# Expert loop: VectorE step reordered so index and one-hot work precede output evacuation, with a matching TensorE wait

A Trainium2 kernel in raw Bass, reviewed for correctness before it was run.

## The reference

~~~python
import math
import jax, jax.numpy as jnp
from jax import lax
import numpy as np
D_MODEL = 1024
BATCH = 1
SEQ = 512
DEPTH = 1
DEC_BATCH = 8
DEC_SEQ = 8
PAST_LEN = 4096
PAGE_SIZE = 128
PLE_DIM = 256
MIX_WIDTH = D_MODEL
MLSTM_WIDTH = MIX_WIDTH // 2
MLSTM_HEADS = 4
MLSTM_DH = MLSTM_WIDTH // MLSTM_HEADS
MLSTM_CHUNK = 64
POOL_WIDTH = MIX_WIDTH - MLSTM_WIDTH
POOL_WINDOWS = (2, 4, 8, 16)
POOL_GROUPS = len(POOL_WINDOWS)
POOL_GDIM = POOL_WIDTH // POOL_GROUPS
POOL_BUF = max(POOL_WINDOWS) - 1
IN_COLS = 4 * MLSTM_WIDTH + 2 * MLSTM_HEADS + POOL_WIDTH
N_EXPERTS = 64
TOP_K = 8
N_EXPERT_GROUPS = 8
TOPK_GROUPS = 4
EXPERT_FF = 256
SHARED_FF = 256
ROUTED_SCALE = 2.5
MOE_BLOCK = 1024
NORM_EPS = 1e-6
kernel_name = "hymba_mlstm_pool_moe_ple_step"
def _rmsnorm(x, g):
    xf = x.astype(jnp.float32)
    y = xf * lax.rsqrt(jnp.mean(xf * xf, axis=-1, keepdims=True) + NORM_EPS)
    return (y * g.astype(jnp.float32)).astype(x.dtype)
def _mlstm(q, k, v, i_pre, log_f, C0, n0, m0):
    B, H, T, DH = q.shape
    L = math.gcd(T, MLSTM_CHUNK)
    NC = T // L
    chunk4 = lambda t: t.reshape(B, H, NC, L, DH).transpose(2, 0, 1, 3, 4)
    chunk3 = lambda t: t.reshape(B, H, NC, L).transpose(2, 0, 1, 3)
    causal = jnp.tril(jnp.ones((L, L), dtype=bool))
    def step(carry, xs):
        C, n, m = carry
        qc, kc, vc, ic, fc = xs
        b = jnp.cumsum(fc, axis=-1)
        d = b[..., :, None] - b[..., None, :] + ic[..., None, :]
        d = jnp.where(causal, d, -jnp.inf)
        inter = b + m[..., None]
        m_t = jnp.maximum(inter, jnp.max(d, axis=-1))
        w_inter = jnp.exp(inter - m_t)
        s = jnp.einsum('bhtd,bhsd->bhts', qc, kc) * jnp.exp(d - m_t[..., None])
        num = w_inter[..., None] * jnp.einsum('bhtd,bhde->bhte', qc, C) + jnp.einsum('bhts,bhse->bhte', s, vc)
        nq = w_inter * jnp.einsum('bhtd,bhd->bht', qc, n) + jnp.sum(s, axis=-1)
        h = num / jnp.maximum(jnp.abs(nq), jnp.exp(-m_t))[..., None]
        b_last = b[..., -1]
        ls = b_last[..., None] - b + ic
        m_new = jnp.maximum(b_last + m, jnp.max(ls, axis=-1))
        fw = jnp.exp(b_last + m - m_new)
        iw = jnp.exp(ls - m_new[..., None])
        C_new = fw[..., None, None] * C + jnp.einsum('bhs,bhsd,bhse->bhde', iw, kc, vc)
        n_new = fw[..., None] * n + jnp.einsum('bhs,bhsd->bhd', iw, kc)
        return (C_new, n_new, m_new), h
    (C, n, m), hs = lax.scan(step, (C0, n0, m0),
                             (chunk4(q), chunk4(k), chunk4(v), chunk3(i_pre), chunk3(log_f)))
    h = hs.transpose(1, 0, 3, 2, 4).reshape(B, T, H, DH)
    return h, C, n, m
def _pool_mixer(u, buf, start_pos, w_pool, pool_scale):
    B, T, C = u.shape
    R = POOL_BUF
    ext = jnp.concatenate([buf, u], axis=1)
    cs = jnp.concatenate([jnp.zeros((B, 1, C), jnp.float32), jnp.cumsum(ext, axis=1)], axis=1)
    pos = start_pos + jnp.arange(T, dtype=jnp.int32)
    outs = []
    for g, w in enumerate(POOL_WINDOWS):
        sl = slice(g * POOL_GDIM, (g + 1) * POOL_GDIM)
        win_sum = cs[:, R + 1:R + 1 + T, sl] - cs[:, R + 1 - w:R + 1 - w + T, sl]
        cnt = jnp.minimum(pos + 1, w).astype(jnp.float32)
        outs.append(win_sum / cnt[None, :, None] - u[..., sl])
    pooled = jnp.stack(outs, axis=2)
    mixed = jnp.einsum('btgc,gcd->btgd', pooled, w_pool.astype(jnp.float32)).reshape(B, T, C)
    return mixed * pool_scale.astype(jnp.float32), ext[:, -R:]
def _moe(x, router_w, router_bias, ex_w1, ex_w3, ex_w2, sh_w1, sh_w3, sh_w2):
    N, D = x.shape
    E, G = N_EXPERTS, N_EXPERT_GROUPS
    scores = jax.nn.sigmoid(jnp.einsum('nd,de->ne', x.astype(jnp.float32), router_w.astype(jnp.float32)))
    biased = scores + router_bias.astype(jnp.float32)
    group_score = jnp.sum(lax.top_k(biased.reshape(N, G, E // G), 2)[0], axis=-1)
    _, gidx = lax.top_k(group_score, TOPK_GROUPS)
    gmask = jnp.sum(jax.nn.one_hot(gidx, G, dtype=jnp.float32), axis=1)
    emask = jnp.repeat(gmask, E // G, axis=1)
    _, eidx = lax.top_k(jnp.where(emask > 0, biased, -jnp.inf), TOP_K)
    sel = jnp.take_along_axis(scores, eidx, axis=-1)
    wts = sel / jnp.sum(sel, axis=-1, keepdims=True) * ROUTED_SCALE
    gates = jnp.sum(jax.nn.one_hot(eidx, E, dtype=jnp.float32) * wts[..., None], axis=1).astype(x.dtype)
    blk = math.gcd(N, MOE_BLOCK)
    def block(args):
        xb, gb = args
        hb = jax.nn.silu(jnp.einsum('nd,edf->nef', xb, ex_w1)) * jnp.einsum('nd,edf->nef', xb, ex_w3)
        return jnp.einsum('nef,efd->nd', hb * gb[..., None], ex_w2)
    routed = lax.map(block, (x.reshape(N // blk, blk, D), gates.reshape(N // blk, blk, E))).reshape(N, D)
    shared = jnp.einsum('nf,fd->nd', jax.nn.silu(x @ sh_w1) * (x @ sh_w3), sh_w2)
    return routed + shared
def _layer(x, p, C0, n0, m0, buf0, start_pos, norm_mix_g, w_in, b_igate, b_fgate, head_norm_g,
           w_pool, pool_scale, w_out, norm_ffn_g, router_w, router_bias, ex_w1, ex_w3, ex_w2,
           sh_w1, sh_w3, sh_w2, norm_ple_g, w_ple_gate, w_ple_proj):
    B, T, _ = x.shape
    H, DH, W = MLSTM_HEADS, MLSTM_DH, MLSTM_WIDTH
    f32 = jnp.float32
    h = _rmsnorm(x, norm_mix_g)
    z = jnp.einsum('btd,dc->btc', h, w_in).astype(f32)
    q, k, v, o = (z[..., i * W:(i + 1) * W] for i in range(4))
    g0 = 4 * W
    i_pre = z[..., g0:g0 + H] + b_igate.astype(f32)
    log_f = jax.nn.log_sigmoid(z[..., g0 + H:g0 + 2 * H] + b_fgate.astype(f32))
    u = z[..., g0 + 2 * H:]
    heads = lambda t: t.reshape(B, T, H, DH).transpose(0, 2, 1, 3)
    h_a, C, n, m = _mlstm(heads(q) * DH ** -0.5, heads(k), heads(v),
                          i_pre.transpose(0, 2, 1), log_f.transpose(0, 2, 1),
                          C0.astype(f32), n0.astype(f32), m0.astype(f32))
    h_a = h_a * lax.rsqrt(jnp.mean(h_a * h_a, axis=-1, keepdims=True) + NORM_EPS)
    h_a = h_a.reshape(B, T, W) * head_norm_g.astype(f32) * jax.nn.sigmoid(o)
    h_b, buf = _pool_mixer(u, buf0.astype(f32), start_pos, w_pool, pool_scale)
    mix = jnp.concatenate([h_a, h_b], axis=-1).astype(x.dtype)
    x = x + jnp.einsum('btc,cd->btd', mix, w_out)
    y = _moe(_rmsnorm(x, norm_ffn_g).reshape(B * T, -1), router_w, router_bias,
             ex_w1, ex_w3, ex_w2, sh_w1, sh_w3, sh_w2).reshape(B, T, -1)
    x = x + y
    gate = jax.nn.sigmoid(jnp.einsum('btd,de->bte', _rmsnorm(x, norm_ple_g), w_ple_gate))
    x = x + jnp.einsum('btp,pd->btd', p, w_ple_proj) * gate
    return x, C, n, m, buf
def setup_inputs(seed: int = 0) -> dict:
    key = jax.random.key(seed)
    ks = jax.random.split(key, 32)
    f32 = jnp.float32
    H, DH = MLSTM_HEADS, MLSTM_DH
    def nrm(k, shape, scale):
        return jax.random.normal(k, shape, f32) * scale
    def gain(k, shape):
        return 1.0 + 0.02 * jax.random.normal(k, shape, f32)
    return {
        "x_prompt": nrm(ks[0], (BATCH, SEQ, D_MODEL), 1.0),
        "x_sample": nrm(ks[1], (DEC_BATCH, DEC_SEQ, D_MODEL), 1.0),
        "p_prompt": nrm(ks[2], (DEPTH, BATCH, SEQ, PLE_DIM), 1.0),
        "p_sample": nrm(ks[3], (DEPTH, DEC_BATCH, DEC_SEQ, PLE_DIM), 1.0),
        "state_C": nrm(ks[4], (DEPTH, DEC_BATCH, H, DH, DH), DH ** -0.5),
        "state_n": nrm(ks[5], (DEPTH, DEC_BATCH, H, DH), 1.0),
        "state_m": nrm(ks[6], (DEPTH, DEC_BATCH, H), 1.0),
        "state_pool": nrm(ks[7], (DEPTH, DEC_BATCH, POOL_BUF, POOL_WIDTH), 1.0),
        "norm_mix_g": gain(ks[8], (DEPTH, D_MODEL)),
        "w_in": nrm(ks[9], (DEPTH, D_MODEL, IN_COLS), D_MODEL ** -0.5),
        "b_igate": nrm(ks[10], (DEPTH, H), 0.1),
        "b_fgate": jnp.linspace(3.0, 6.0, H, dtype=f32)[None, :] + nrm(ks[11], (DEPTH, H), 0.1),
        "head_norm_g": gain(ks[12], (DEPTH, MLSTM_WIDTH)),
        "w_pool": nrm(ks[13], (DEPTH, POOL_GROUPS, POOL_GDIM, POOL_GDIM), POOL_GDIM ** -0.5),
        "pool_scale": gain(ks[14], (DEPTH, POOL_WIDTH)),
        "w_out": nrm(ks[15], (DEPTH, MIX_WIDTH, D_MODEL), MIX_WIDTH ** -0.5),
        "norm_ffn_g": gain(ks[16], (DEPTH, D_MODEL)),
        "router_w": nrm(ks[17], (DEPTH, D_MODEL, N_EXPERTS), D_MODEL ** -0.5),
        "router_bias": nrm(ks[18], (DEPTH, N_EXPERTS), 0.01),
        "ex_w1": nrm(ks[19], (DEPTH, N_EXPERTS, D_MODEL, EXPERT_FF), D_MODEL ** -0.5),
        "ex_w3": nrm(ks[20], (DEPTH, N_EXPERTS, D_MODEL, EXPERT_FF), D_MODEL ** -0.5),
        "ex_w2": nrm(ks[21], (DEPTH, N_EXPERTS, EXPERT_FF, D_MODEL), EXPERT_FF ** -0.5),
        "sh_w1": nrm(ks[22], (DEPTH, D_MODEL, SHARED_FF), D_MODEL ** -0.5),
        "sh_w3": nrm(ks[23], (DEPTH, D_MODEL, SHARED_FF), D_MODEL ** -0.5),
        "sh_w2": nrm(ks[24], (DEPTH, SHARED_FF, D_MODEL), SHARED_FF ** -0.5),
        "norm_ple_g": gain(ks[25], (DEPTH, D_MODEL)),
        "w_ple_gate": nrm(ks[26], (DEPTH, D_MODEL, D_MODEL), D_MODEL ** -0.5),
        "w_ple_proj": nrm(ks[27], (DEPTH, PLE_DIM, D_MODEL), PLE_DIM ** -0.5),
        "final_norm_g": gain(ks[28], (D_MODEL,)),
    }
def reference(x_prompt, x_sample, p_prompt, p_sample, state_C, state_n, state_m, state_pool,
              norm_mix_g, w_in, b_igate, b_fgate, head_norm_g, w_pool, pool_scale, w_out,
              norm_ffn_g, router_w, router_bias, ex_w1, ex_w3, ex_w2, sh_w1, sh_w3, sh_w2,
              norm_ple_g, w_ple_gate, w_ple_proj, final_norm_g):
    f32 = jnp.float32
    H, DH = MLSTM_HEADS, MLSTM_DH
    B = x_prompt.shape[0]
    xp, xs = x_prompt, x_sample
    Cp, Np, Mp, Bp = [], [], [], []
    Cs, Ns, Ms, Bs = [], [], [], []
    for l in range(DEPTH):
        lw = (norm_mix_g[l], w_in[l], b_igate[l], b_fgate[l], head_norm_g[l], w_pool[l], pool_scale[l],
              w_out[l], norm_ffn_g[l], router_w[l], router_bias[l], ex_w1[l], ex_w3[l], ex_w2[l],
              sh_w1[l], sh_w3[l], sh_w2[l], norm_ple_g[l], w_ple_gate[l], w_ple_proj[l])
        xp, c, n, m, bf = _layer(xp, p_prompt[l], jnp.zeros((B, H, DH, DH), f32), jnp.zeros((B, H, DH), f32),
                                 jnp.zeros((B, H), f32), jnp.zeros((B, POOL_BUF, POOL_WIDTH), f32), 0, *lw)
        Cp.append(c); Np.append(n); Mp.append(m); Bp.append(bf)
        xs, c, n, m, bf = _layer(xs, p_sample[l], state_C[l], state_n[l], state_m[l], state_pool[l],
                                 PAST_LEN, *lw)
        Cs.append(c); Ns.append(n); Ms.append(m); Bs.append(bf)
    y_prompt = _rmsnorm(xp, final_norm_g)
    y_sample = _rmsnorm(xs, final_norm_g)
    return (y_prompt, y_sample, jnp.stack(Cp), jnp.stack(Np), jnp.stack(Mp), jnp.stack(Bp),
            jnp.stack(Cs), jnp.stack(Ns), jnp.stack(Ms), jnp.stack(Bs))
_drawn_inputs = setup_inputs
def setup_inputs(seed=0):
    import zlib
    import numpy as np
    out = dict(_drawn_inputs(seed))
    spreads = {}
    factors = {'norm_ple_g': 50.325, 'final_norm_g': 7.473}
    for name, (base, spread) in spreads.items():
        noise = np.random.default_rng([zlib.crc32(name.encode()), seed]).standard_normal(out[name].shape)
        drawn = base * np.exp(spread * noise) if base else spread * noise
        out[name] = __import__('jax').numpy.asarray(drawn.astype(out[name].dtype))
    for name, factor in factors.items():
        out[name] = (out[name] * factor).astype(out[name].dtype)
    return out
~~~

## The kernel before

This version passed the check below.

Parts that the change does not touch are left out, as marked.

~~~python
from contextlib import ExitStack
import concourse.bass as bass
from concourse import mybir
F32 = mybir.dt.float32
I32 = mybir.dt.int32
BF16 = mybir.dt.bfloat16
ALU = mybir.AluOpType
ACT = mybir.ActivationFunctionType
AX = mybir.AxisListType
P = 128
EPS = 1e-6
NEG = -1e30
FAR = 1 << 14
ROUTED_SCALE = 2.5
WINDOWS = (2, 4, 8, 16)
def psum_groups(NT, H, KH):
    g = [(("g1",), "v")]
    for i in range(NT):
        g += [(("x1T", i, 0), "v"), (("x1T", i, 1), "v")]
    g += [(("rB", 0), "s"), (("rB", 1), "s"), (("g",), "v")]
    g += [(("q", j, n), "v") for j in range(H) for n in range(2)]
    g += [(("k", j, n), "v") for j in range(H) for n in range(2)]
# ... lines 23 to 80 left out
def decoder_step(nc, x_prompt, x_sample, p_prompt, p_sample, state_C, state_n, state_m, state_pool,
# ... lines 82 to 86 left out
    _, SEQ, DM = x_prompt.shape
    NB, DS, _ = x_sample.shape
    H = state_C.shape[2]
    NE = ex_w1.shape[1]
    FF = ex_w1.shape[3]
    PLE = p_prompt.shape[3]
    R = state_pool.shape[2]
    NP_ = SEQ // P
    NT = NP_ + 1
    NS = NB * DS
    T = SEQ + NS
    TH = T // 2
    TAIL = tail_order(NT)
    KT = DM // P
    MW = H * P
    DE = P + 1
    ROWS = [P] * NP_ + [NS]
    SEGP = R + SEQ
    SEGS = R + DS
    EXT = SEGP + NB * SEGS
    NG = 8
    K = 8
    LANE = 32
    PASSES = -(-T // (3 * LANE))
    AHEAD = 6
    HALF = expert_steps("SPPPQPPPSQQ")
    HS = len(HALF)
    HP = NE // 2
    STEPS = 2 * HS
    DEPTH = 6
    FIXED = 3
    HOMES = [0, 1, 2, 3, 4, 0, 1, 3, 2, 4, 0, 3, 1, 2, 4, 3, 0, 1, 2, 4, 3, 1, 0, 2, 4, 1, 3, 0, 2, 1, 3, 4]
    LOADS = [HOMES.count(k) for k in range(5)]
    ENDS = {}
    for n, (_, places, _) in enumerate(HALF):
        for p in places:
            ENDS[p] = n
    REFILL = {n: [] for n in range(HS)}
# ... lines 125 to 130 left out
    LANES = {"S": 4, "P": 3, "Q": 2}
    SHARED_ORDER = [0, 1, NP_, 2, 3]
    NY = 2 * NP_ + 1
    SECOND = {10: (0, 1, 2), 21: (3,), 22: (4, 5), 33: (6, 7, 8)}
    assert [n for j in sorted(SECOND) for n in SECOND[j]] == list(range(NY))
    TE = NE + 7
    assert (SEQ, NS, DM, H, NE, FF, PLE, R) == (512, 64, 1024, 4, 64, 256, 256, 15)
    STORES = 1 + 1 + NB + 2 + 1 + NB + 2
    BLK = [0]
# ... lines 140 to 142 left out
    with ctx:
        def sb(name, shape, dt=F32):
            return ctx.enter_context(nc.sbuf_tensor(name, shape, dt))
        def sem(name):
            return ctx.enter_context(nc.semaphore(name))
        def tok(i):
            return slice(P * i, P * i + ROWS[i])
        xs_dram = nc.dram_tensor("xs_dram", [T, DM], F32).ap()
        m_dram = nc.dram_tensor("m_dram", [H, SEQ], F32).ap()
        xs_quarter = xs_dram.rearrange("t (q n) -> (t q) n", q=4)
        y_dram = nc.dram_tensor("y_dram", [K * T + 2, DM], F32).ap()
# ... lines 154 to 190 left out
        ARENA = 25450
# ... lines 192 to 261 left out
        WORDS = 2 * KT * FF
# ... lines 263 to 268 left out
        NC = 5 * NT
# ... lines 270 to 323 left out
        QS = NB * (NS + DS)
# ... lines 325 to 348 left out
        bank = [ctx.enter_context(nc.psum_tensor(f"bank{k}", [P, 512], F32)) for k in range(8)]
# ... lines 350 to 385 left out
        s_scatter = [sem("s_scatter0"), sem("s_scatter1")]
        (s_cols, s_inq, s_onehot, s_index, s_picked, s_gate, s_h, s_xgT, s_out1, s_silu, s_hT, s_out0,
         s_psel, s_mm1, s_pht, s_mm2) = (sem(n) for n in (
             "s_cols", "s_inq", "s_onehot", "s_index", "s_picked", "s_gate", "s_h", "s_xgT", "s_out1", "s_silu",
             "s_hT", "s_out0", "s_psel", "s_mm1", "s_pht", "s_mm2"))
        s_y8 = [[sem(f"s_y8_{b}{q}") for q in range(4)] for b in range(2)]
        s_pj, s_xsum = sem("s_pj"), sem("s_xsum")
# ... lines 393 to 397 left out
        GROUPS = psum_groups(NT, H, KT)
        AT = {key: n for n, (key, _) in enumerate(GROUPS)}
# ... lines 400 to 403 left out
        def free_bank(pe, *key):
            g = AT[key]
            if g >= 8:
                e, n = ORD[GROUPS[g - 8][0]]
                pe.wait_ge(drained[e], n)
            return bank[g % 8]
        def full_bank(eng, *key):
            eng.wait_ge(filled, AT[key] + 1)
            return bank[AT[key] % 8]
        def after(eng, *key):
            eng.wait_ge(filled, AT[key] + 1)
# ... lines 415 to 422 left out
        CH = ["q", "k", "u", "v", "o", "wo0", "wo1", "gt0", "gt1"]
        wcol0 = {"q": 0, "k": MW, "v": 2 * MW, "o": 3 * MW, "u": 4 * MW + 2 * H}
        LAST = {"q": ("q", 3, 1), "k": ("k", 3, 1), "u": ("u", 3, 1), "v": ("v", 4), "o": ("o", 3),
                "wo0": ("wo", 4, 0), "wo1": ("wo", 4, 0)}
        def chunk(name):
            return ring[:, CH.index(name) % 2, :]
        def chunk_in(eng, name):
            c = CH.index(name)
            eng.wait_ge(s_ring[c % 2], 16 * (c // 2 + 1))
        def kind(j):
            return HALF[j % HS][0]
        def shares(j):
            return kind(j) != "S"
        def places(j):
            return [HP * (j // HS) + p for p in HALF[j % HS][1]]
        def turn_of(j):
            return HALF[j % HS][2]
        def joins(j):
            return kind(j) == "Q" or (kind(j) == "P" and turn_of(j) == 0)
        def depth(j):
            return j % STEPS % DEPTH
        def home(p):
# ... lines 445 to 448 left out
        Y_BANKS = (0, 1, 3)
        SHARED = [0]
        for j in range(2 * STEPS):
            SHARED.append(SHARED[-1] + joins(j))
        def bc(dram_row, n=P):
            return dram_row.partition_broadcast(n)
        block = ctx.enter_context(nc.Block())
        @block.sync
        def _(sp):
# ... lines 458 to 466 left out
            def load_chunk(name):
                c = CH.index(name)
                if c >= 2:
                    after(sp, *LAST[CH[c - 2]])
# ... lines 471 to 555 left out
            def load2(k, e):
                sp.dma_start(w2s[k], ex_w2[0, bass.ds(e, 1)].rearrange("a (p c) n -> p (a c) n", c=2)
                             ).then_inc(s_w2[k], 16)
            def expert(m):
                return sp.value_load(order[0:1, bass.ds(m, 1)], min_val=0, max_val=NE - 1)
            after(sp, "wo", NP_, 0)
# ... lines 562 to 577 left out
            sp.wait_ge(s_order, 2)
            e, f = expert(3), expert(4)
            wait_drained(sp, "pT", NT - 1)
            load13(home(4), f)
# ... lines 582 to 588 left out
            def half_pass(done, place, stop):
                e = {}
                for n in range(HS + 1):
                    now = [p for p in REFILL[n] if p < stop] if n < HS else []
                    then = [p for p in REFILL[n - 1] if p < stop] if n else []
                    for p in now:
                        e[p] = expert(place(p))
                    if now:
                        sp.wait_ge(s_mm1, done + (n + 1))
# ... lines 598 to 603 left out
            with sp.Fori(0, passes * 2 - 1) as h:
                half_pass(h * HS, lambda p: sp.snap((h * HP + p) % NE), HP + 5)
            more = sp.value_load(np_i[0:1, 1:2], min_val=0, max_val=PASSES - 1)
            half_pass(more * STEPS + HS, lambda p: HP + p, HP)
            sp.wait_ge(s_mm1, more * STEPS + (max(SECOND) + 1))
            for n in range(2):
# ... lines 610 to 643 left out
        def _(pool):
# ... lines 645 to 803 left out
            RANKS = {"S": FIXED - 1, "P": FIXED + 1, "Q": NE - HP // 16 * 6}
# ... lines 805 to 839 left out
            def gather(at, j):
                b, k = j % 2, depth(j)
                pool.wait_ge(s_index, at)
                wait_on_its_own()
# ... lines 844 to 852 left out
            with pool.Fori(0, passes, 1) as r:
                def scatter(base, j):
                    b = (j + 1) % 2
                    pool.wait_ge(s_out0, base + j)
                    pool.wait_ge(s_out1, base + j)
                    wait_on_its_own()
                    pool.indirect_dma_start(y_dram, bass.IndirectOffsetOnAxis(outrow[b][:, 0:1], 0),
# ... lines 860 to 883 left out
        def _(act):
# ... lines 885 to 1022 left out
            with act.Fori(0, passes, 1) as r:
                def out(base, half, j):
                    b = (j + 1) % 2
                    act.wait_ge(s_mm2, base + j)
                    act.wait_ge(s_scatter[b], half + (j + 1) // 2 * 16)
                    act.copy(og[b][:, 0:512], bank[5][:, :]).then_inc(s_out0, 1)
                def step(base, half, j, first=False):
                    act.wait_ge(s_mm1, base + (j + 1))
                    act.activation(hs, bank[2][:, 0:FF], ACT.Silu).then_inc(s_silu, 1)
                    if not first:
                        out(base, half, j)
                    act.wait_ge(s_pht, base + (j + 1))
                    act.copy(hT, bank[4][:, 0:2 * P].rearrange("p (c t) -> p c t", t=P)).then_inc(s_hT, 1)
                for j in range(STEPS):
                    step(r * STEPS, r * (STEPS * 8), j, j == 0)
# ... lines 1038 to 1098 left out
        def _(dve):
# ... lines 1100 to 1491 left out
            dve.wait_ge(s_split, 2)
            def expert(m):
                return dve.value_load(order[0:1, bass.ds(m, 1)], min_val=0, max_val=NE + AHEAD - 1)
            def one_hot(at, b, e, w, lanes):
# ... lines 1496 to 1506 left out
            def one_hot_common(n, e, w, lanes):
# ... lines 1508 to 1516 left out
                dve.tensor_tensor(valqx[:, :, 0:w], inqx[:, :, 0:w].unsqueeze(3).to_broadcast([P, NT, w, 6]),
                                  colsx[:, 2 * NT:NC].bitcast(BF16).rearrange("p (i c) -> p i c", i=NT).unsqueeze(2)
                                  .to_broadcast([P, NT, w, 6]), ALU.mult)
            def one_hots(base, mixed, j, own, common):
                if joins(j):
                    w, lanes = (3, iotam[:, :]) if kind(j) == "P" else (2, iotar[:, :])
                    one_hot_common(mixed + SHARED[j + 1], common, w, lanes)
                w, lanes = {"S": (4, iotaq[:, :]), "P": (3, iotam[:, :]), "Q": (2, iotar[:, :])}[kind(j)]
                one_hot(base + (j + 1), j % 2, own, w, lanes).then_inc(s_onehot, 1)
            def index(at, k, b, t, done):
                got = b[:, 6 * t:6 * t + 24].rearrange("p (a c) -> p a c", c=6)
                dve.tensor_reduce(token[k % 2][:, :], got[:, :, 0:2], AX.X, ALU.add).then_inc(s_token, 1)
                dve.tensor_tensor(picked, got, diagq[:, :].unsqueeze(2).to_broadcast([P, 4, 6]), ALU.mult
                                  ).then_inc(s_picked, 1)
                dve.wait_ge(s_token, at)
                dve.tensor_scalar(slot[k][:, :], token[k % 2][:, :], 0.5, quarter[:, 0:1], ALU.mult, ALU.add
                                  ).then_inc(s_index, 1)
                dve.wait_ge(s_picked, at)
                dve.tensor_reduce(rowf[k % 2][:, :], picked[:, :, 0:3], AX.XY, ALU.add).then_inc(s_gate, 1)
                done(dve.tensor_reduce(gate[k][:, :], picked[:, :, 3:6], AX.XY, ALU.add))
                dve.wait_ge(s_gate, at)
                dve.tensor_scalar(yrow[k][:, :], rowf[k % 2][:, :], 8.0 * FAR, None, ALU.add)
            def first_index(j):
                index(j + 1, j, full_bank(dve, "pk", j), turn_of(j), lambda ins: drain("v", ins, "pk", j))
            def turned_rows(at, b):
                dve.wait_ge(s_gather[b], at)
                dve.transpose(xgT[b][:, :, :].rearrange("p c (a t) -> p a c t", t=32),
                              xg[b].rearrange("p (a c t) -> p a c t", c=KT, t=32)).then_inc(s_xgT, 1)
            heads = [NE - 1 - k for k in range(FIXED)]
            one_hots(0, 0, 0, heads[0], None)
            first_index(0)
            one_hots(0, 0, 1, heads[1], heads[2])
            wait_drained(dve, "ord")
            dve.wait_ge(s_order, 2)
            heads += [expert(k) for k in range(FIXED, AHEAD - 1)]
            first_index(1)
            one_hots(0, 0, 2, heads[3], None)
            link(dve.tensor_scalar(np_k[:, :], np_k[:, :], 6, 1023, ALU.arith_shift_right, ALU.bitwise_and))
            link(dve.tensor_copy(np_c[:, :], np_k[:, :]))
            link(dve.tensor_tensor(np_c[:, :], np_c[:, :], np_w[:, :], ALU.mult))
            link(dve.tensor_reduce(np_f[0:1, 3:4], np_c[:, :], AX.X, ALU.max))
            link(dve.tensor_tensor(np_f[0:1, 0:1], np_f[0:1, 0:1], np_f[0:1, 3:4], ALU.max))
            link(dve.tensor_scalar(np_f[0:1, 1:2], np_f[0:1, 0:1], -0.5, 1.0 / P, ALU.add, ALU.mult))
            link(dve.tensor_scalar(np_c[:, 0:PASSES - 1], iotaf[0:1, 1:PASSES], np_f[0:1, 1:2], None, ALU.is_lt))
            link(dve.tensor_reduce(np_f[0:1, 2:3], np_c[:, 0:PASSES - 1], AX.X, ALU.add))
            dve.tensor_copy(np_i[0:1, 1:2], np_f[0:1, 2:3])
            dve.tensor_scalar(np_i[0:1, 0:1], np_f[0:1, 2:3], 1.0, None, ALU.add).then_inc(s_np, 1)
            dve.wait_ge(s_silu_sh, NT)
            after(dve, "shT", 2)
            dve.tensor_tensor(hh, hu, hs, ALU.mult).then_inc(s_hsh, 1)
            first_index(2)
            turned_rows(64, 0)
            one_hots(0, 0, 3, heads[4], None)
            turned_rows(64, 1)
            heads += [expert(AHEAD - 1)]
            for k in range(AHEAD):
                row = table[:, bass.ds(heads[k], 1), :]
                dve.tensor_copy(table[:, NE + k:NE + k + 1, 0:NT], row[:, :, 0:NT])
                dve.tensor_scalar(table[:, NE + k:NE + k + 1, NT:2 * NT], row[:, :, NT:2 * NT],
                                  (-4.0, -3.0, -3.0, -3.0, -3.0, -3.0)[k], None, ALU.add)
                dve.tensor_copy(table[:, NE + k:NE + k + 1, 2 * NT:NC], row[:, :, 2 * NT:NC])
            dve.wait_ge(s_np, 1)
            passes = dve.value_load(np_i[0:1, 0:1], min_val=1, max_val=PASSES)
            with dve.Fori(0, passes, 1) as r:
                def out(base, half, j):
                    b = (j + 1) % 2
                    dve.wait_ge(s_mm2, base + j)
                    dve.wait_ge(s_scatter[b], half + (j + 1) // 2 * 16)
                    dve.tensor_copy(outrow[b][:, :], yrow[depth(j - 1)][:, :])
                    dve.tensor_copy(og[b][:, 512:DM], bank[6][:, :]).then_inc(s_out1, 1)
                def add_second(ys, n):
                    dve.wait_ge(s_yf, ys + (n + 1))
                    b = bank[Y_BANKS[n % 3]]
                    if n == 0:
                        parts = [(x[0:NS, NP_, 0:512], b[0:NS, :]), (x[0:NS, NP_, 512:DM], b[NS:2 * NS, :])]
                    else:
                        c = 512 * ((n - 1) % 2)
                        parts = [(x[:, (n - 1) // 2, c:c + 512], b[:, :])]
                    for into, y in parts:
                        ins = dve.scalar_tensor_tensor(out=into, in0=y, scalar=in_first[0:y.shape[0], :], in1=into,
                                                       op0=ALU.mult, op1=ALU.add)
                    ins.then_inc(s_yd, 1)
                def step(base, half, rows, mixed, ys, j, first=False):
                    dve.wait_ge(s_silu, base + (j + 1))
                    dve.scalar_tensor_tensor(out=hh, in0=bank[2][:, FF:2 * FF], scalar=gate[depth(j)][:, 0:1],
                                             in1=hs, op0=ALU.mult, op1=ALU.mult).then_inc(s_h, 1)
                    if not first:
                        out(base, half, j)
                    for n in SECOND.get(j, ()):
                        add_second(ys, n)
                    dve.wait_ge(s_psel, base + (j + 1))
                    index(base + (j + 4), depth(j + 3), bank[7], turn_of(j + 3), lambda ins: None)
                    turned_rows(rows + (j // 2 + 2) * 64, j % 2)
                    own, common = (places(j + 4) + [None])[0:2]
                    one_hots(base, mixed, j + 4, expert(own), expert(common) if joins(j + 4) else None)
                for j in range(STEPS):
                    step(r * STEPS, r * (STEPS * 8), r * (STEPS * 32), r * SHARED[STEPS], r * NY, j, j == 0)
                out(r * STEPS, r * (STEPS * 8), STEPS)
                dve.wait_ge(s_onehot, r * STEPS + (STEPS + 4))
                dve.tensor_scalar(iotaq[:, :], iotaq[:, :], 4.0, None, ALU.add).then_inc(s_place, 1)
                dve.tensor_scalar(iotam[:, :], iotam[:, :], 3.0, None, ALU.add).then_inc(s_place, 1)
                dve.tensor_scalar(iotar[:, :], iotar[:, :], 2.0, None, ALU.add).then_inc(s_place, 1)
                dve.wait_ge(s_yd, r * NY + NY)
                dve.memset(in_first, 0.0).then_inc(s_place, 1)
                dve.wait_ge(s_place, r * 4 + 4)
            dve.wait_ge(s_gather[0], passes * (STEPS * 32) + 64)
            dve.wait_ge(s_gather[1], passes * (STEPS * 32) + 64)
            dve.wait_ge(s_xgT, passes * STEPS + 2)
            def add_up(a):
                i = TAIL[a]
                r = ROWS[i]
                if i == NP_:
                    b = full_bank(dve, "ysum")
                    dve.tensor_tensor(x[0:r, i, 0:512], b[0:r, :], x[0:r, i, 0:512], ALU.add)
                    drain("v", dve.tensor_tensor(x[0:r, i, 512:DM], b[r:2 * r, :], x[0:r, i, 512:DM], ALU.add),
                          "ysum")
                    wait_drained(dve, "ysum")
                    dve.sem_inc(s_xsum, 1)
                    return
                y = y8[a % 2][0:r]
                for q in range(1, 4):
                    for p in range(2 if q == 1 else 1):
                        dve.wait_ge(s_y8[a % 2][q - p], 16 * ((a + 1) // 2))
                    link(dve.tensor_tensor(y[:, 0:2], y[:, 0:2], y[:, 2 * q:2 * q + 2], ALU.add))
                link(dve.tensor_tensor(x[0:r, i, :], y[:, 0], x[0:r, i, :], ALU.add))
                dve.tensor_tensor(x[0:r, i, :], y[:, 1], x[0:r, i, :], ALU.add).then_inc(s_xsum, 1)
            def x3t(a):
                i = TAIL[a]
                r = ROWS[i]
                b = full_bank(dve, "x3T", i, 0)
                drain("v", dve.tensor_tensor(
                    xT[:, 0:4, tok(i)], b[:, :].rearrange("p (c t) -> p c t", t=P)[:, :, 0:r],
                    g3[:, 0:4].unsqueeze(2).to_broadcast([P, 4, r]), ALU.mult), "x3T", i, 0)
            def embed(a):
                i = TAIL[a]
                r = ROWS[i]
                wait_drained(dve, "gt", i, 1 if i < NP_ else 0)
                g = gsig[a % 2][0:r, :]
                link(dve.scalar_tensor_tensor(out=g, in0=g, scalar=1.0, in1=proj[0:r, i, :],
                                              op0=ALU.add, op1=ALU.mult))
                dve.scalar_tensor_tensor(out=x[0:r, i, :], in0=g, scalar=0.5, in1=x[0:r, i, :],
                                         op0=ALU.mult, op1=ALU.add).then_inc(s_x3, 1)
            def embed_half(n):
                i = TAIL[NT - 1]
                half = slice(512 * n, 512 * n + 512)
                wait_drained(dve, "gt", i, n)
                g = gsig[(NT - 1) % 2][:, half]
                link(dve.scalar_tensor_tensor(out=g, in0=g, scalar=1.0, in1=proj[:, i, half], op0=ALU.add,
                                              op1=ALU.mult))
                dve.scalar_tensor_tensor(out=x[:, i, half], in0=g, scalar=0.5, in1=x[:, i, half], op0=ALU.mult,
                                         op1=ALU.add).then_inc(s_x3, 1)
            def final_half(n):
                i = TAIL[NT - 1]
                half = slice(512 * n, 512 * n + 512)
                dve.scalar_tensor_tensor(out=x[:, i, half], in0=x[:, i, half], scalar=rstdf[:, i:i + 1],
                                         in1=g_b[:, half], op0=ALU.mult, op1=ALU.mult).then_inc(s_y, 1)
            def final(a):
                i = TAIL[a]
                r = ROWS[i]
                dve.wait_ge(s_rstdf, a + 1)
                dve.scalar_tensor_tensor(out=x[0:r, i, :], in0=x[0:r, i, :], scalar=rstdf[0:r, i:i + 1],
                                         in1=g_b[0:r, :], op0=ALU.mult, op1=ALU.mult).then_inc(s_y, 1)
            dve.wait_ge(s_ga, 32)
            dve.wait_ge(s_gb, 32)
            add_up(0)
            x3t(0)
            add_up(1)
            x3t(1)
            for a in range(2, NT):
                add_up(a)
                x3t(a)
                embed(a - 2)
                if a >= 3:
                    final(a - 3)
            embed(NT - 2)
# ... lines 1692 to 1699 left out
        def _(pe):
# ... lines 1701 to 1742 left out
            for name in ("q", "k", "u"):
                chunk_in(pe, name)
                w = chunk(name).rearrange("p (c n) -> p c n", n=512)
                for j in range(H):
                    for n in range(2):
                        b = free_bank(pe, name, j, n)
                        reduce_over(b[:, 0:TH], lambda c: w[:, c, P * j:P * j + P],
                                    lambda c: xT[:, c, TH * n:TH * n + TH], KT).then_inc(filled, 1)
            pe.wait_ge(s_state, 32)
            b = free_bank(pe, "buf")
# ... lines 1753 to 1755 left out
            def natural(key, i):
                b = free_bank(pe, key, i)
                w = chunk(key).rearrange("p (c n) -> p c n", n=512)
                if i == NP_:
                    two_lanes(b, sample, lambda c: w[:, c, 0:256], lambda c: w[:, c, 256:512], 256, KT
                              ).then_inc(filled, 1)
                    return
                reduce_over(b[0:ROWS[i], :], lambda c: xT[:, c, tok(i)], lambda c: w[:, c, :], KT
                            ).then_inc(filled, 1)
            chunk_in(pe, "v")
# ... lines 1766 to 1808 left out
            W = 2 * NS + NB
# ... lines 1810 to 1823 left out
            def prompt_state(h):
                wait_drained(pe, "kn", h)
                b = free_bank(pe, "Cp", h)
                reduce_over(b[:, 0:DE], lambda c: kw[:, h % 2, c, :], lambda c: v[:, c, h, :], NP_).then_inc(filled, 1)
            def turn_ha(i):
                pe.wait_ge(s_ha, i + 1)
# ... lines 1830 to 1841 left out
            def wo(i, n):
                if i == NP_:
                    b = free_bank(pe, "wo", i, 0)
                    w = [chunk(f"wo{n}").rearrange("p (c n) -> p c n", n=512) for n in range(2)]
                    two_lanes(b, lambda c: mixT[:, c, tok(i)], lambda c: w[0][:, c, :], lambda c: w[1][:, c, :],
                              512, KT).then_inc(filled, 1)
                    return
# ... lines 1849 to 1851 left out
                w = chunk(f"wo{n}").rearrange("p (c n) -> p c n", n=512)
                reduce_over(b[0:ROWS[i], :], lambda c: mixT[:, c, tok(i)], lambda c: w[:, c, :], KT
                            ).then_inc(filled, 1)
            def turn_x(i):
                pe.wait_ge(s_xs, i + 1)
                turn("x2T", i, xs2[i % 2])
            def router(i):
# ... lines 1859 to 1861 left out
                b = free_bank(pe, "r", i)
                reduce_over(b[0:r, 0:NE], lambda c: xT[:, c, tok(i)], lambda c: rw[:, c, :], KT).then_inc(filled, 1)
            def first(i, c0=0, c1=KT):
                r = ROWS[i]
                b = free_bank(pe, "sh", i)
                if i == NP_:
                    two_lanes(b, sample, lambda c: sw13[:, 0, c, :], lambda c: sw13[:, 1, c, :], FF, KT
                              ).then_inc(filled, 1)
                    return
# ... lines 1871 to 1874 left out
            def turn_h(i):
                r = ROWS[i]
                pe.wait_ge(s_hsh, SHARED_ORDER.index(i) + 1)
                b = free_bank(pe, "shT", i)
                for c in range(2):
# ... lines 1880 to 1972 left out
            first(2, 4, KT)
            def pick(at, b, out, j, common):
                t, w = turn_of(j), LANES[kind(j)]
                pe.wait_ge(s_onehot, at)
                for i in range(NT):
                    ins = pe.matmul(out[:, 6 * t:6 * t + 6 * w], match32[b][:, i].rearrange("p q j -> p (q j)"),
                                    valq[b][:, i, 0:w].rearrange("p a c -> p (a c)"), start=(i == 0),
                                    stop=(i == NT - 1))
                if common:
                    wx = 3 if kind(j) == "P" else 2
                    for i in range(NT):
                        ins = pe.matmul(out[:, 6 * (w + t):6 * (w + wx)], matchx[:, i].rearrange("p q j -> p (q j)"),
                                        valqx[:, i, t:wx].rearrange("p a c -> p (a c)"), start=(i == 0),
                                        stop=(i == NT - 1))
                return ins
            def first_pick(j):
                b = free_bank(pe, "pk", j)
                pick(j + 1, j % 2, b, j, j > 0).then_inc(filled, 1)
            first_pick(0)
            turn_h(NP_)
            pe.wait_ge(s_p, 16 * NT)
            for i in range(NT):
                r = ROWS[i]
                b = free_bank(pe, "pT", i)
                for c in range(2):
                    ins = pe.transpose(b[:, P * c:P * c + r], ptile[0:r, i, P * c:P * c + P], ident[0:r, 0:r])
                ins.then_inc(filled, 1)
            first(3, 0, 2)
            first_pick(1)
            first(3, 2, KT)
            turn_h(2)
            first_pick(2)
            turn_h(3)
            pe.wait_ge(s_np, 1)
            passes = pe.value_load(np_i[0:1, 0:1], min_val=1, max_val=PASSES)
            for key, _ in GROUPS[AT["shT", 3] - 7:AT["shT", 3] + 1]:
                wait_drained(pe, *key)
            with pe.Fori(0, passes, 1) as r:
                def lanes(j):
                    n = P * LANES[kind(j)] // 4
                    return (slice(0, n), slice(n, P)) if shares(j) else (slice(0, P),)
                def in_lanes(b, j, lhs, rhs, start, stop):
                    if kind(j) != "P":
                        for t, p in zip(lanes(j), places(j)):
                            ins = pe.matmul(b[t, :], lhs[:, t], rhs(home(p)), start=start, stop=stop)
                        return ins
                    own, common = places(j)
                    for lane in range(4):
                        t = slice(LANE * lane, LANE * lane + LANE)
                        ins = pe.matmul(b[t, :], lhs[:, t], rhs(home(own if lane < 3 else common)), start=start,
                                        stop=stop)
                    return ins
                def mm2(base, r, j):
                    pe.wait_ge(s_hT, base + (j + 1))
                    for p in places(j):
                        pe.wait_ge(s_w2[home(p)], r * (LOADS[home(p)] * 32) + (loads_before(p) * 16 + 16))
                    for half in range(2):
                        n = slice(512 * half, 512 * half + 512)
                        for c in range(2):
                            ins = in_lanes(bank[5 + half], j, hT[:, c], lambda k: w2s[k][:, c, n], c == 0, c == 1)
                    ins.then_inc(s_mm2, 1)
                def second(ys, n):
                    if n >= 3:
                        pe.wait_ge(s_yd, ys + (n - 2))
                    else:
                        pe.wait_ge(s_sh2, 16)
                    b = bank[Y_BANKS[n % 3]]
                    if n == 0:
                        h = hTs[NP_]
                        two_lanes(b, lambda c: h[:, c], lambda c: sw2[:, c, 0:512], lambda c: sw2[:, c, 512:DM], 512, 2
                                  ).then_inc(s_yf, 1)
                        return
                    h, at = hTs[(n - 1) // 2], 512 * ((n - 1) % 2)
                    reduce_over(b[:, :], lambda c: h[:, c], lambda c: sw2[:, c, at:at + 512], 2).then_inc(s_yf, 1)
                def step(base, r, j):
                    b = j % 2
                    for n in SECOND.get(j, ()):
                        second(r * NY, n)
                    for p in places(j):
                        pe.wait_ge(s_w13[home(p)], r * (LOADS[home(p)] * 64) + (loads_before(p) * 32 + 32))
                    pe.wait_ge(s_xgT, base + (j + 1))
                    for c in range(KT):
                        wc = 2 * (c % 4) + c // 4
                        ins = in_lanes(bank[2], j, xgT[b][:, c], lambda k: w13[k][:, :, wc, :], c == 0, c == KT - 1)
                    ins.then_inc(s_mm1, 1)
                    pe.wait_ge(s_gate, base + (j + 3))
                    pick(base + (j + 4), (j + 3) % 2, bank[7], j + 3, joins(j + 3) or j == 0).then_inc(s_psel, 1)
                    if j:
                        mm2(base, r, j - 1)
                    pe.wait_ge(s_h, base + (j + 1))
                    for c in range(2):
                        ins = pe.transpose(bank[4][:, P * c:P * c + P], hh[:, c:FF:2], ident[:, :])
                    ins.then_inc(s_pht, 1)
                for j in range(STEPS):
                    step(r * STEPS, r, j)
                pe.wait_ge(s_out1, r * STEPS + (STEPS - 1))
                mm2(r * STEPS, r, STEPS - 1)
            def pj(i):
                r = ROWS[i]
                w = w_pj
                if i == NP_:
                    b = free_bank(pe, "pj", i, 0)
                    two_lanes(b, lambda c: pT(i)[:, c], lambda c: w[:, c, 0], lambda c: w[:, c, 1], 512, 2
                              ).then_inc(filled, 1)
                    return
                for n in range(2):
                    pj_half(i, n)
            def pj_half(i, n):
                b = free_bank(pe, "pj", i, n)
                leave_loop(AT["pj", i, n] % 8)
                reduce_over(b[:, :], lambda c: pT(i)[:, c], lambda c: w_pj[:, c, n], 2).then_inc(filled, 1)
            def leave_loop(k):
                if k == 5:
                    pe.wait_ge(s_out0, passes * STEPS)
                if k == 6:
                    pe.wait_ge(s_out1, passes * STEPS)
                if k == 7:
                    pe.wait_ge(s_gate, passes * STEPS + 3)
            def ysum():
                y = y8[0]
                b = free_bank(pe, "ysum")
                for n in range(2):
                    pe.wait_ge(s_ys[n], 16)
                    for k in range(2 * n, 2 * n + 2):
                        pe.matmul(b[0:NS, :], pairs[:, :], y[:, k, 0:512], start=(k == 0), stop=(k == 3))
                        ins = pe.matmul(b[NS:P, :], pairs[:, :], y[:, k, 512:DM], start=(k == 0), stop=(k == 3))
                ins.then_inc(filled, 1)
            def gate_part(i, n, c0, c1):
                r = ROWS[i]
                w = chunk(f"gt{n}").rearrange("p (c n) -> p c n", n=512)
                for c in range(c0, c1):
                    ins = pe.matmul(bank[AT["gt", i, n] % 8][0:r, :], xT[:, c, tok(i)], w[:, c, :], start=(c == 0),
                                    stop=(c == KT - 1))
                return ins
            def norm3(a):
                if a == NT:
                    return
                i = TAIL[a]
                r = ROWS[i]
                pe.wait_ge(s_xsum, a + 1)
                for n in range(2):
                    b = free_bank(pe, "x3T", i, n)
                    for c in range(4):
                        s = (4 * n + c) * P
                        ins = pe.transpose(b[:, P * c:P * c + r], x[0:r, i, s:s + P], ident[0:r, 0:r])
                    ins.then_inc(filled, 1)
            pe.wait_ge(s_yd, passes * NY)
            pe.wait_ge(s_pj, 32)
            wait_drained(pe, "pT", NT - 1)
            for a in range(4):
                pj(TAIL[a])
            ysum()
            pj_half(TAIL[4], 0)
            norm3(0)
            pj_half(TAIL[4], 1)
            for n in range(2):
                chunk_in(pe, f"gt{n}")
                wait_drained(pe, "x3T", NP_, n)
            b = free_bank(pe, "gt", NP_, 0)
            w = [chunk(f"gt{n}").rearrange("p (c n) -> p c n", n=512) for n in range(2)]
            two_lanes(b, sample, lambda c: w[0][:, c, :], lambda c: w[1][:, c, :], 512, KT).then_inc(filled, 1)
            norm3(1)
            for a in range(1, NT):
                i = TAIL[a]
                free_bank(pe, "gt", i, 0)
                wait_drained(pe, "x3T", i, 0)
                gate_part(i, 0, 0, KT // 2)
                wait_drained(pe, "x3T", i, 1)
# ... lines 2141 to 2145 left out
_INS = ["x_prompt", "x_sample", "p_prompt", "p_sample", "state_C", "state_n", "state_m", "state_pool",
# ... lines 2147 to 2149 left out
_OUTS = ["y_prompt", "y_sample", "C_prompt", "n_prompt", "m_prompt", "pool_prompt",
         "C_sample", "n_sample", "m_sample", "pool_sample"]
def kernel(**inputs):
# ... lines 2153 to 2158 left out
    for name in _INS:
        a = _np.ascontiguousarray(inputs[name])
        arrays[f"in_{name}"] = a
        args.append(nc.dram_tensor(f"in_{name}", a.shape, _mybir.dt.from_np(a.dtype), kind="ExternalInput").ap())
    depth, batch = inputs["p_prompt"].shape[:2]
    heads, dh = inputs["state_n"].shape[2:]
    rows, width = inputs["state_pool"].shape[2:]
    nb = inputs["x_sample"].shape[0]
    shapes = [inputs["x_prompt"].shape, inputs["x_sample"].shape]
    for b in (batch, nb):
        shapes += [(depth, b, heads, dh, dh), (depth, b, heads, dh), (depth, b, heads), (depth, b, rows, width)]
    for name, shape in zip(_OUTS, shapes):
        args.append(nc.dram_tensor(f"out_{name}", shape, _mybir.dt.float32, kind="ExternalOutput").ap())
# ... lines 2172 to 2175 left out
~~~

## The change

The change shortens the path from one expert step's token pick to the next. In each step VectorE now computes the row indices and the next one-hot masks right after the gated product, and only then evacuates the previous step's second matmul and adds the shared-expert pieces. The one-hot semaphore no longer implies that `bank[6]` has been read, so TensorE gets an explicit wait on `s_out1` before `mm2` writes banks 5 and 6 again.

~~~diff
--- before.py
+++ after.py
@@ -1599,17 +1599,17 @@
                 def step(base, half, rows, mixed, ys, j, first=False):
                     dve.wait_ge(s_silu, base + (j + 1))
                     dve.scalar_tensor_tensor(out=hh, in0=bank[2][:, FF:2 * FF], scalar=gate[depth(j)][:, 0:1],
                                              in1=hs, op0=ALU.mult, op1=ALU.mult).then_inc(s_h, 1)
+                    dve.wait_ge(s_psel, base + (j + 1))
+                    index(base + (j + 4), depth(j + 3), bank[7], turn_of(j + 3), lambda ins: None)
+                    own, common = (places(j + 4) + [None])[0:2]
+                    one_hots(base, mixed, j + 4, expert(own), expert(common) if joins(j + 4) else None)
                     if not first:
                         out(base, half, j)
                     for n in SECOND.get(j, ()):
                         add_second(ys, n)
-                    dve.wait_ge(s_psel, base + (j + 1))
-                    index(base + (j + 4), depth(j + 3), bank[7], turn_of(j + 3), lambda ins: None)
                     turned_rows(rows + (j // 2 + 2) * 64, j % 2)
-                    own, common = (places(j + 4) + [None])[0:2]
-                    one_hots(base, mixed, j + 4, expert(own), expert(common) if joins(j + 4) else None)
                 for j in range(STEPS):
                     step(r * STEPS, r * (STEPS * 8), r * (STEPS * 32), r * SHARED[STEPS], r * NY, j, j == 0)
                 out(r * STEPS, r * (STEPS * 8), STEPS)
                 dve.wait_ge(s_onehot, r * STEPS + (STEPS + 4))
@@ -2056,8 +2056,10 @@
                         ins = in_lanes(bank[2], j, xgT[b][:, c], lambda k: w13[k][:, :, wc, :], c == 0, c == KT - 1)
                     ins.then_inc(s_mm1, 1)
                     pe.wait_ge(s_gate, base + (j + 3))
                     pick(base + (j + 4), (j + 3) % 2, bank[7], j + 3, joins(j + 3) or j == 0).then_inc(s_psel, 1)
+                    if j > 1:
+                        pe.wait_ge(s_out1, base + (j - 1))
                     if j:
                         mm2(base, r, j - 1)
                     pe.wait_ge(s_h, base + (j + 1))
                     for c in range(2):
~~~

## The check

The check is the build for the chip, then a run in the instruction-level simulator with its race detector on. The run must end, and the outputs must be finite and agree with the reference within bounds. The ways it can end:

A. it passes
B. a data race: two accesses to the same memory (SBUF, PSUM or DRAM) that nothing orders, a PSUM bank conflict among them
C. a semaphore race: a wait that different increments can meet, or an increment or clear that is not ordered with a wait and can change what the wait sees
D. deadlock or hang: instructions wait on each other for ever, whether the build finds the cycle, the simulator stops, or the run times out
E. NaN or inf turns up in an output or on the way
F. wrong values: finite, but they differ from the reference by more than the check allows
G. a read of memory that was never written or still holds another tile's data, or an access out of bounds
H. the build refuses the kernel: no space, an operand or instruction that the hardware rules do not allow, or a check of the builder such as low-precision accumulation
I. the chip stops the program with an error

## The review, before the run

**PSUM banks 5 and 6.** `mm2(j-1)` overwrites what `out(j-1)` reads.
- Bank 5 is still covered: ScalarE runs `out` before the `hT` copy, and `mm2` waits on `s_hT, base + (j + 1)`, called with j-1.
- Bank 6 used to be covered by `s_onehot`, which came after `out` on VectorE. It is now covered by `pe.wait_ge(s_out1, base + (j - 1))`. `out(j-1)` is the (j-1)th increment of the trip, so the count is right.
- For j = 1 no wait is added. TensorE step 0 waits on `s_h, base + 1`, which VectorE issues after the previous trip's `out(STEPS)`. Safe.

**Bank 7.** `pick` waits on `s_gate, base + (j + 3)`, three prologue increments plus one per step. Both reads of the bank precede that increment. Safe.

**Masks.** `one_hots(j+4)` overwrites `match32[j%2]`, `matchx` and `valqx`. It still follows the `s_psel, base + (j + 1)` wait, so the picks that read the old masks are done.

**xg and xgT.** `index(j+3)` releases the gather into `xg[(j+3)%2]`. Its old contents were turned in step j-1, earlier on VectorE. `turned_rows` in step j still follows `s_psel`, hence `mm1(j)`. Safe.

**Deadlock.** TensorE step j needs `out(j-1)`. That needs `mm2(j-2)`, issued in TensorE step j-1, and an older scatter. VectorE step j needs the pick of TensorE step j, which precedes the new wait. No cycle. The `SECOND` handshakes keep their counts: n = 3 at step 21 needs one `s_yd`, and n = 8 at step 33 needs six.

**The index rings (`slot`, `gate`, `yrow`).** `index` in step j writes `yrow[depth(j + 3)]`. `out` in step j reads `yrow[depth(j - 1)]`. The old order read first and wrote second; the new order writes first. Within a trip the two are four apart in a ring of six, so they differ. The wrap needs numbers, because `depth` is `j % STEPS % DEPTH`.

The string "SPPPQPPPSQQ" has 2 S, 6 P and 3 Q. A P covers four experts in three steps, which gives 2 + 24 + 6 = 32 = `HP` places. The bases in `RANKS` fit 4 S, 48 P and 12 Q experts in all. So HS = 2 + 18 + 3 = 23 and STEPS = 46, and 46 % 6 = 4:
- Step 43: `index` writes depth(46) = 0, then `out` reads depth(42) = 0.
- Step 44: it writes depth(47) = 1, then reads depth(43) = 1.
- Step 45: it writes depth(48) = 2, then reads depth(44) = 2.

At the end of every trip the ring is effectively four deep. The old read-then-write order needed exactly four; the new order needs five. So `dve.tensor_copy(outrow[b][:, :], yrow[depth(j - 1)][:, :])` copies the destination rows of the next pass's steps 0, 1 and 2. `gate` escapes because `hh` reads it before `index`. `slot` escapes because its gather finished earlier.

This is a single engine, and the one-hot instructions in between include waits on VectorE's own later increments (`s_cols`, `s_inq`), which cover the `yrow` write, so the race detector probably has nothing to report. The values are simply those of another step.

**Consequence.** Steps 42, 43 and 44 (a P, an S and a Q step) scatter to the wrong rows. With one pass the lookahead lanes should be empty. Their `rowf` is then 0 and `yrow` is 8·FAR = 131072, far beyond the `K * T + 2` rows of `y_dram`; such lanes are presumably dropped. With more passes these steps still miss their own rows.

Several hundred of the 4608 rows therefore stay unwritten. No visible line initialises `y_dram`, so those bytes are the simulator's NaN fill. The NaN enters `x` and then the y outputs. If a hidden line zeroes `y_dram`, the result is finite and wrong.

Shapes, dtypes and operand rules are unchanged by the move. The place that deserves the least trust is `yrow` at the trip wrap.

Chances: A 4%, B 6%, C 1%, D 3%, E 62%, F 14%, G 9%, H 0.5%, I 0.5%.

Forecast: E

## The result

The version produced NaN or inf.

~~~text
NonfiniteError: y_dram has 10240 nan elements, 3.90625%
~~~

## The repair

A later version passed the same check. Against the failing version:

~~~diff
--- before.py
+++ after.py
@@ -1572,52 +1572,57 @@
             for k in range(AHEAD):
                 row = table[:, bass.ds(heads[k], 1), :]
                 dve.tensor_copy(table[:, NE + k:NE + k + 1, 0:NT], row[:, :, 0:NT])
                 dve.tensor_scalar(table[:, NE + k:NE + k + 1, NT:2 * NT], row[:, :, NT:2 * NT],
                                   (-4.0, -3.0, -3.0, -3.0, -3.0, -3.0)[k], None, ALU.add)
                 dve.tensor_copy(table[:, NE + k:NE + k + 1, 2 * NT:NC], row[:, :, 2 * NT:NC])
             dve.wait_ge(s_np, 1)
             passes = dve.value_load(np_i[0:1, 0:1], min_val=1, max_val=PASSES)
             with dve.Fori(0, passes, 1) as r:
-                def out(base, half, j):
+                def out_rows(half, j):
+                    b = (j + 1) % 2
+                    dve.wait_ge(s_scatter[b], half + (j + 1) // 2 * 16)
+                    dve.tensor_copy(outrow[b][:, :], yrow[depth(j - 1)][:, :])
+                def out(base, j):
                     b = (j + 1) % 2
                     dve.wait_ge(s_mm2, base + j)
-                    dve.wait_ge(s_scatter[b], half + (j + 1) // 2 * 16)
-                    dve.tensor_copy(outrow[b][:, :], yrow[depth(j - 1)][:, :])
                     dve.tensor_copy(og[b][:, 512:DM], bank[6][:, :]).then_inc(s_out1, 1)
                 def add_second(ys, n):
                     dve.wait_ge(s_yf, ys + (n + 1))
                     b = bank[Y_BANKS[n % 3]]
                     if n == 0:
                         parts = [(x[0:NS, NP_, 0:512], b[0:NS, :]), (x[0:NS, NP_, 512:DM], b[NS:2 * NS, :])]
                     else:
                         c = 512 * ((n - 1) % 2)
                         parts = [(x[:, (n - 1) // 2, c:c + 512], b[:, :])]
                     for into, y in parts:
                         ins = dve.scalar_tensor_tensor(out=into, in0=y, scalar=in_first[0:y.shape[0], :], in1=into,
                                                        op0=ALU.mult, op1=ALU.add)
                     ins.then_inc(s_yd, 1)
                 def step(base, half, rows, mixed, ys, j, first=False):
                     dve.wait_ge(s_silu, base + (j + 1))
                     dve.scalar_tensor_tensor(out=hh, in0=bank[2][:, FF:2 * FF], scalar=gate[depth(j)][:, 0:1],
                                              in1=hs, op0=ALU.mult, op1=ALU.mult).then_inc(s_h, 1)
+                    if not first:
+                        out_rows(half, j)
                     dve.wait_ge(s_psel, base + (j + 1))
                     index(base + (j + 4), depth(j + 3), bank[7], turn_of(j + 3), lambda ins: None)
                     own, common = (places(j + 4) + [None])[0:2]
                     one_hots(base, mixed, j + 4, expert(own), expert(common) if joins(j + 4) else None)
                     if not first:
-                        out(base, half, j)
+                        out(base, j)
                     for n in SECOND.get(j, ()):
                         add_second(ys, n)
                     turned_rows(rows + (j // 2 + 2) * 64, j % 2)
                 for j in range(STEPS):
                     step(r * STEPS, r * (STEPS * 8), r * (STEPS * 32), r * SHARED[STEPS], r * NY, j, j == 0)
-                out(r * STEPS, r * (STEPS * 8), STEPS)
+                out_rows(r * (STEPS * 8), STEPS)
+                out(r * STEPS, STEPS)
                 dve.wait_ge(s_onehot, r * STEPS + (STEPS + 4))
                 dve.tensor_scalar(iotaq[:, :], iotaq[:, :], 4.0, None, ALU.add).then_inc(s_place, 1)
                 dve.tensor_scalar(iotam[:, :], iotam[:, :], 3.0, None, ALU.add).then_inc(s_place, 1)
                 dve.tensor_scalar(iotar[:, :], iotar[:, :], 2.0, None, ALU.add).then_inc(s_place, 1)
                 dve.wait_ge(s_yd, r * NY + NY)
                 dve.memset(in_first, 0.0).then_inc(s_place, 1)
                 dve.wait_ge(s_place, r * 4 + 4)
             dve.wait_ge(s_gather[0], passes * (STEPS * 32) + 64)
             dve.wait_ge(s_gather[1], passes * (STEPS * 32) + 64)
~~~

## Which parts matter

Each of these was run through the same check:

- the repair without its part at lines 1603 to 1603 (from `dve.wait_ge(s_psel, base + (j + 1))`) of the failing version: read memory that it had not written, or went out of bounds ("RuntimeError: Attempt to read data for sbuf tensor outrow0 (id: 54) accessed memory that's uninitialized")

## Why

**The fault.** The change moved `index(base + (j + 4), depth(j + 3), bank[7], ...)` in front of `out(base, half, j)`. In step j, `index` ends by writing `yrow[depth(j + 3)]`. `out` reads `yrow[depth(j - 1)]` with `dve.tensor_copy(outrow[b][:, :], yrow[depth(j - 1)][:, :])`. The old order read first and then wrote.

Inside a trip the two are four places apart in a ring of six and never meet. The ring, however, restarts each trip, because `depth` is `j % STEPS % DEPTH`. With STEPS = 46 (two halves of 23 steps, counted from the string "SPPPQPPPSQQ") and DEPTH = 6:
- step 43: `index` writes slot depth(46) = 0, then `out` reads depth(42) = 0;
- step 44: it writes depth(47) = 1, then reads depth(43) = 1;
- step 45: it writes depth(48) = 2, then reads depth(44) = 2.

The closing `out` of the trip reads depth(45) = 3, which is untouched. So the scatters of steps 42, 43 and 44 use the destination rows of the next pass's steps 0, 1 and 2. In the last pass such lanes should be empty. Their row would then be 8·FAR = 131072, past the 4610 rows of `y_dram`. The real destination rows of those three steps are not written.

**The message.** 10240 elements at 3.90625% means 262144 elements were looked at, which is 256 rows of 1024. The NaN count, 10240, is that of ten whole rows. The whole of `y_dram` holds 4,720,640 elements, so the percentage is of one read, not of the tensor. Ten unwritten rows, still holding the simulator's NaN fill, fit this.

**The repair.** `out` is split. `out_rows` waits for the scatter and copies `yrow[depth(j - 1)]` into `outrow`. It is called before the `s_psel` wait and therefore before `index`, so read-before-write is restored while the bank 6 copy stays late. This cures the fault. `og[b]` remains protected, because the scatter wait still precedes its copy in program order. The call `out_rows(r * (STEPS * 8), STEPS)` and the changed signature of `out` only carry the split through to the end of the trip. The TensorE wait on `s_out1` is the same in both versions and has nothing to do with the fault.

**The run of parts.** Without the `out_rows` call in `step`, the check stops on uninitialised `outrow0`. Only `out_rows(..., STEPS)` is left then, and it writes `outrow[1]`, since (46 + 1) % 2 = 1. That run shows that nothing else had written `outrow[0]` before the read that stopped it. It does not test the call's position; the position rests on the ring arithmetic.

**Not settled.** The evidence does not show which read of `y_dram` reported, how many passes ran, or how many rows were missing in all. The scatter's bounds handling and the body of `expert_steps` are left out.

## On a chip

Yes, by the code: the clobbered `yrow` is plain program order on VectorE, so three steps of every pass would scatter to the wrong rows or to none. The sums would then take in whatever `y_dram` held there, giving wrong outputs with no error that anything above points to; nothing shown says what unwritten DRAM contains on a chip.

## The review in hindsight

The review was right. The step that decided it was working the ring through the trip wrap instead of stopping at "four apart in a ring of six": 46 % 6 = 4, so steps 43, 44 and 45 write a slot just before reading it. It then followed the wrong rows to unwritten `y_dram` and chose E over F because no visible line initialises that tensor.

It expected the NaN to travel on: "The NaN enters `x` and then the y outputs." The check names `y_dram` itself, so it stopped earlier; the letter is the same. "Several hundred of the 4608 rows" is not confirmed by the message, which counts ten rows of one 256-row read.

The figure HS = 23 was inferred, since `expert_steps` is left out. The places adding up to `HP` = 32 supported it.

## What to carry to other kernels

When work on one engine is reordered, list every ring that a moved statement writes and every ring that a passed-over statement reads or writes, and the reverse, then compare slots with real indices. Do this at the loop wrap as well: a ring indexed by `j % STEPS % DEPTH` is shallower there whenever DEPTH does not divide STEPS. Here the failing run reported no race for a read and write swapped within one engine; the fault surfaced as NaN elements in a DRAM buffer.
